# A change to a kernel

A Trainium2 kernel in Tile. Each change is traced through the code before it is run; then its result is given, and at the end why.

## The inputs

From the reference program:

~~~python
D_MODEL = 1024
BATCH = 1
SEQ = 512
DEPTH = 1
PLE_DIM = 256
ATTN_HEADS = 8
ATTN_KV_HEADS = 2
ATTN_HEAD_DIM = 64
ATTN_GROUPS = ATTN_HEADS // ATTN_KV_HEADS
WINDOW = 128
ATTN_BLOCK = 128
ROPE_THETA = 10000.0
DN_HEADS = 4
DN_HEAD_DIM = 128
DN_CONV = 4
DN_CHUNK = 64
D_FF = 4 * D_MODEL
EPS = 1e-6
ATTN_Q = ATTN_HEADS * ATTN_HEAD_DIM
ATTN_KV = ATTN_KV_HEADS * ATTN_HEAD_DIM
DN_W = DN_HEADS * DN_HEAD_DIM
MIX_WIDTH = ATTN_Q + DN_W
SPLIT_SIZES = (ATTN_Q, ATTN_KV, ATTN_KV, DN_W, DN_W, DN_W, DN_W, DN_HEADS, DN_HEADS)
D_IN = sum(SPLIT_SIZES)
CONV_CH = 3 * DN_W
RET_HEADS = 4
RET_DK = 128
RET_DV = 256
RET_CHUNK = 128
DIFF_HEADS = 4
DIFF_DK = 128
DIFF_DV = 256
Q_BLOCK = 128
N_GROUPS = 4
EXPERTS_PER_GROUP = 8
N_EXPERTS = 32
TOP_K = 2
D_EXPERT = 512
MOE_BLOCK = 128
RET_QK = 512
RET_V = 1024
DIFF_QK = 1024
DIFF_V = 1024
IN_OFFSETS = (512, 1024, 2048, 3072, 4096, 5120, 6144, 7168)
D_IN_2 = 8192
_drawn_inputs = setup_inputs
def setup_inputs(seed=0):
    out = dict(first_inputs(seed))
    for name, value in second_inputs(seed + 1).items():
        if name != "x":
            out[name + "_2"] = value
    return out
def setup_inputs(seed=0):
    import zlib
    import numpy as np
    out = dict(_drawn_inputs(seed))
    spreads = {}
    factors = {'sinks': 4.029,
     'norm_ple': 12.241,
     'lam_k2_2': 2.759,
     'diff_norm_2': 3.633,
     'b_router_expert_2': 3.697,
     'norm_final_2': 8.466,
     'b_router_group_2': 3.398}
    for name, (base, spread) in spreads.items():
        noise = np.random.default_rng([zlib.crc32(name.encode()), seed]).standard_normal(out[name].shape)
        drawn = base * np.exp(spread * noise) if base else spread * noise
        out[name] = __import__('jax').numpy.asarray(drawn.astype(out[name].dtype))
    for name, factor in factors.items():
        out[name] = (out[name] * factor).astype(out[name].dtype)
    return out
~~~

## The kernel

This version passes the check below. Parts that the changes do not touch are left out, as marked.

~~~python
from contextlib import ExitStack
import numpy as np
import concourse.bass as bass
import concourse.tile as tile
from concourse import mybir
from concourse._compat import with_exitstack
F32 = mybir.dt.float32
F32R = mybir.dt.float32r
I32 = mybir.dt.int32
AF = mybir.ActivationFunctionType
ALU = mybir.AluOpType
AX = mybir.AxisListType
PSUM = bass.MemoryType.PSUM
P = 128
S = 512
NT = S // P
D = 1024
KT = D // P
EPS = 1e-6
NEG = -1e30
NE = 32
DE = 512
BASE = 64
NSLOT = 2 * BASE + 512
BIG = 4096.0
_VECS = [("g_mix", 8), ("g_mlp", 8), ("g_ple", 8), ("g_fin", 8), ("g_mix2", 8), ("g_ffn2", 8),
         ("dn_norm", 1), ("diff_norm", 2), ("c", 8), ("conv", 48), ("lam", 4), ("sinks", 8),
         ("a_log", 16), ("dt_bias", 16), ("b_ada", 48), ("b_rt", 36)]
_VOFF = {}
# ... lines 30 to 33 left out
NVEC = _n
_CONSTS0 = [("ident", 128)]
_CONSTS1 = [("madd", 128), ("lev", 7 * 128), ("utri", 128), ("sel_last", 128), ("mask_s", 256)]
_CONSTSR = [("cos1", 512), ("sin1", 512)]
# ... lines 38 to 40 left out
def _offsets(spec):
    off, n = {}, 0
    for k, w in spec:
        off[k] = (n, w)
        n += w
    return off, n
_GROUPS = {"c0": _CONSTS0, "c1": _CONSTS1, "cr": _CONSTSR, "c3": _CONSTS3, "c2": _CONSTS2}
_COFF = {g: _offsets(spec) for g, spec in _GROUPS.items()}
_CGRP = {k: g for g, spec in _GROUPS.items() for k, _ in spec}
# ... lines 50 to 82 left out
    slots = np.concatenate([np.arange(BASE), np.arange(BASE + 512)]).astype(f32)
# ... lines 84 to 92 left out
def _wt(w):
    k, n = w.shape
    return np.ascontiguousarray(w.reshape(k // P, P, n // P, P).transpose(1, 2, 0, 3)).reshape(P, -1)
def _col(v):
    return v.reshape(-1, P).T
def _bc(v):
    v = np.asarray(v).reshape(1, -1)
    return np.broadcast_to(v, (P, v.shape[1]))
def _pack(I):
    A = {}
    I = {k: np.asarray(v) for k, v in I.items()}
# ... lines 104 to 123 left out
    rq, rk, rv, rg, dq, dk, dv, gr, gd = np.split(w2, [512, 1024, 2048, 3072, 4096, 5120, 6144, 7168], axis=1)
    parts = []
# ... lines 126 to 159 left out
    v["a_log"] = _bc(np.tile(I["a_log"][0], 4))
    v["dt_bias"] = _bc(np.tile(I["dt_bias"][0], 4))
# ... lines 162 to 168 left out
class K:
    def __init__(self, ctx, tc, T, out, dbg=None):
        self.out = out
        self.ctx, self.tc, self.nc, self.T = ctx, tc, tc.nc, T
        self.dbg = dbg or (lambda name, ap: None)
        self.cp = ctx.enter_context(tc.tile_pool(name="cp", bufs=1))
        self.ps = ctx.enter_context(tc.tile_pool(name="ps", bufs=4, space=PSUM))
        self.right = ctx.enter_context(ExitStack())
        self.wp = self.right.enter_context(self.pool("wp", "right"))
        self.hp = self.right.enter_context(self.pool("hp", "right"))
    def pool(self, name, side=None):
        return self.tc.tile_pool(name=name, bufs=1, side=side, reuse_waits="tile")
    def acc(self, name="acc"):
        return self.ps.tile([P, 512], F32, name=name, tag="acc", bufs=3)
    def pt(self, name="pt"):
        return self.ps.tile([P, 512], F32, name=name, tag="pt", bufs=4)
    def v(self, name, i=0, n=1):
        o = _VOFF[name][0]
        return self.vecs[:, o + i:o + i + n]
    def c(self, name, a=0, b=None):
        g = _CGRP[name]
        o, w = _COFF[g][0][name]
        return self.ct[g][:, o + a:o + (w if b is None else b)]
    def load_consts(self, pool, g):
        self.ct[g] = pool.tile([P, _COFF[g][1]], F32, name="ct_" + g)
        self.nc.scalar.dma_start(self.ct[g], self.T[g])
    def split(self, hi, lo, src, scale=None):
        nc = self.nc
        if scale is None:
            nc.scalar.activation(hi, src, AF.Copy)
            nc.vector.tensor_sub(lo, src, hi.bitcast(F32))
        else:
            nc.scalar.activation(hi, src, AF.Identity, scale=scale)
            nc.vector.scalar_tensor_tensor(lo, src, scale, hi.bitcast(F32), op0=ALU.mult, op1=ALU.subtract)
    def wchunk(self, ap):
        nc = self.nc
        raw = self.wp.tile([P, 1024], F32, name="wraw", bufs=4)
        hi = self.wp.tile([P, 1024], F32R, name="whi", bufs=3)
        lo = self.wp.tile([P, 1024], F32R, name="wlo", bufs=3)
        nc.sync.dma_start(raw, ap)
        self.split(hi, lo, raw)
        return hi, lo
    def wtile(self, name, i):
        return self.wchunk(self.T[name][:, i * 1024:(i + 1) * 1024])
    def mm3(self, ps, w, uh, ul, off=0, start=True, stop=True):
        nc = self.nc
        hi, lo = w
        n = len(uh)
        for k in range(n):
            ws = slice(off + k * P, off + (k + 1) * P)
            nc.tensor.matmul(ps, hi[:, ws], uh[k], start=(start and k == 0), stop=False)
            nc.tensor.matmul(ps, hi[:, ws], ul[k], start=False, stop=False)
            nc.tensor.matmul(ps, lo[:, ws], uh[k], start=False, stop=(stop and k == n - 1))
    def rsqrt(self, pool, src, m, scale, name):
        nc = self.nc
        ms = pool.tile([P, m], F32, name=name + "_ms", tag="rs_ms", bufs=2)
        r = pool.tile([P, m], F32, name=name + "_r", tag="rs_r", bufs=2)
        t = pool.tile([P, m], F32, name=name + "_t", tag="rs_t", bufs=2)
        o = pool.tile([P, m], F32, name=name, tag=name, bufs=1)
        nc.vector.tensor_scalar(ms, src, float(scale), EPS, op0=ALU.mult, op1=ALU.add)
        nc.scalar.activation(r, ms, AF.Ln)
        nc.scalar.activation(r, r, AF.Exp, scale=-0.5)
# ... lines 231 to 234 left out
        return o
    def rowsum(self, ps, acc):
        for j in range(NT):
            self.nc.tensor.matmul(ps[:, j:j + 1], acc[:, j * P:(j + 1) * P], self.ones[:, :1], start=True, stop=True)
    def rowbc(self, ps, col, n=NT):
        for j in range(n):
            self.nc.tensor.matmul(ps[:, j * P:(j + 1) * P], col[:, j:j + 1].to_broadcast([P, P]),
                                  self.c("ident"), start=True, stop=True)
    def transposes(self, ps, srcs, ident=None):
        for j, s in enumerate(srcs):
            self.nc.tensor.transpose(ps[:, j * P:(j + 1) * P], s, ident if ident is not None else self.c("ident"))
    def consts_in(self):
        nc, T = self.nc, self.T
        self.vecs = self.cp.tile([P, NVEC], F32, name="vecs")
        nc.scalar.dma_start(self.vecs, T["vecs"])
        self.ct = {}
        self.load_consts(self.cp, "c0")
        self.ones = self.cp.tile([P, P], F32, name="ones")
        nc.gpsimd.memset(self.ones, 1.0)
    def u_tiles(self):
        t = [[self.hp.tile([P, S], F32R, name=f"u{i}", tag="u", bufs=16) for i in range(KT)] for _ in range(2)]
        return t
    def first(self):
        nc, tc, T = self.nc, self.tc, self.T
        self.hT = [self.hp.tile([P, S], F32, name=f"hT{k}") for k in range(KT)]
        for k in range(KT):
            nc.scalar.dma_start(self.hT[k], T["xT"][:, k * S:(k + 1) * S])
        self.mod = self.cp.tile([P, 48], F32, name="modT")
        self.w_rt = self.hp.tile([P, KT * 36], F32, name="w_rt")
# ... lines 264 to 272 left out
    def norm_begin(self, gname, ap):
        nc = self.nc
        tmp = lambda n: ap.tile([P, S], F32, name=n, tag="tmp", bufs=6)
        uh, ul = self.u_tiles()
        ss = ap.tile([P, S], F32, name="ss")
# ... lines 278 to 283 left out
        ps = self.pt("ps_ss")
# ... lines 285 to 288 left out
        rb = ap.tile([P, S], F32, name="rb")
        nc.scalar.activation(rb, pb, AF.Copy)
        return uh, ul, rb
    def mixer1(self):
        nc, tc, T = self.nc, self.tc, self.T
        with ExitStack() as es:
            ap = es.enter_context(self.pool("m1"))
            tmp = lambda n, w=S: ap.tile([P, w], F32, name=n, tag="tmp", bufs=6)
            big = lambda n: ap.tile([P, S], F32, name=n, tag="g", bufs=10)
# ... lines 298 to 300 left out
            qkv = {n: ap.tile([P, 4, S], F32, name=n) for n in ("kT", "qT")}
            vb = ap.tile([P, 4, NT, P], F32, name="vb")
            gb = ap.tile([P, NT, 8], F32, name="gb")
# ... lines 304 to 306 left out
            def tile_(n):
                ps = self.acc()
                self.mm3(ps, self.wtile("w_in", n), uh, ul)
                return ps
# ... lines 311 to 315 left out
                nc.tensor.transpose(pg[:, c * 8:(c + 1) * 8], t8[0:8, c * P:(c + 1) * P], self.c("ident")[0:8, 0:8])
            nc.vector.tensor_copy(gb, pg[:, :32].rearrange("p (c x) -> p c x", c=NT))
            G = self.gates(ap, gb)
            def conv(ps, ch, dst):
                xp = tmp("xp", S + 3)
                nc.gpsimd.memset(xp[:, 0:3], 0.0)
                nc.vector.tensor_mul(xp[:, 3:], ps, rb)
                y = tmp("cy")
                cw = lambda j: self.v("conv", ch * 4 + j)
                nc.scalar.activation(y, xp[:, 0:S], AF.Identity, scale=cw(0))
                for j in range(1, 4):
                    nc.vector.scalar_tensor_tensor(y, xp[:, j:j + S], cw(j), y, op0=ALU.mult, op1=ALU.add)
                nc.scalar.activation(dst, y, AF.Silu)
# ... lines 329 to 389 left out
    def gates(self, ap, gb):
        nc = self.nc
        t = lambda n: ap.tile([P, NT, 4], F32, name=n)
# ... lines 393 to 395 left out
        nc.scalar.activation(beta, b_, AF.Exp, scale=-1.0)
# ... lines 397 to 401 left out
        nc.scalar.activation(y, y, AF.Exp, scale=-1.0)
# ... lines 403 to 416 left out
        gc = ap.tile([P, 16], F32, name="gc")
# ... lines 418 to 420 left out
        dl = ap.tile([P, 16], F32, name="dlast")
        nc.scalar.activation(dl, pl[:, 0:16], AF.Exp)
        kd = ap.tile([P, 16], F32, name="kdec")
        nc.vector.tensor_sub(kd, pl[:, 0:16], gc)
        nc.scalar.activation(kd, kd, AF.Exp)
        eg = ap.tile([P, 16], F32, name="egc")
        nc.scalar.activation(eg, gc, AF.Exp)
        bf = beta.rearrange("p c h -> p (c h)")
        be = ap.tile([P, 16], F32, name="begc")
        nc.vector.tensor_mul(be, bf, eg)
        return dict(beta=bf, gc=gc, dl=dl, kd=kd, be=be)
    def delta(self, ap, kT, qT, vb, G, z, dh, dl, big, tmp):
        nc = self.nc
        H = 4
        r4 = lambda t: t.rearrange("p (h c) -> p h c", h=H)
        bch = lambda cols: cols.unsqueeze(2).to_broadcast([P, H, P])
        S_ = None
        oT = [big("oT") for _ in range(H)]
        ident4 = self.c("ident").unsqueeze(1).to_broadcast([P, H, P])
        for c in range(NT):
            sl = slice(c * P, (c + 1) * P)
            w = lambda n, b=1: ap.tile([P, H, P], F32, name=n, bufs=b)
            x = lambda n: ap.tile([P, H, P], F32, name=n, tag="dw", bufs=6)
# ... lines 444 to 472 left out
            nc.vector.tensor_mul(kb, r4(pk2), bch(col("be")))
            nc.vector.tensor_mul(kd, r4(pk2), bch(col("kd")))
            lv = lambda i: self.c("lev", i * P, (i + 1) * P).unsqueeze(1).to_broadcast([P, H, P])
            U = w("U", 2)
# ... lines 477 to 483 left out
            for i in range(1, 7):
# ... lines 485 to 489 left out
                A = x("A")
# ... lines 491 to 503 left out
                U = U2
# ... lines 505 to 530 left out
            if c < NT - 1:
# ... lines 532 to 541 left out
                S_ = S2
# ... lines 543 to 556 left out
    def sliding(self, ap, akT, aqT, avT, dh, dl):
# ... lines 558 to 561 left out
        v = ap.tile([P, NT, P], F32, name="av")
        nc.scalar.activation(v, pv.rearrange("p (c d) -> p c d", c=NT), AF.Copy)
        col = lambda n: ap.tile([P, 4], F32, name=n, bufs=2)
        for n in range(NT):
# ... lines 566 to 569 left out
            for g in range(2):
# ... lines 571 to 573 left out
                s = ap.tile([P, 4, 256], F32, name="as", bufs=2)
# ... lines 575 to 591 left out
                for kt in range(nk // P):
                    pp = self.pt("pap")
                    self.transposes(pp, [s[:, i, kt * P:(kt + 1) * P] for i in range(4)])
                    pT = ap.tile([P, 512], F32, name="apT", tag="tmp", bufs=6)
# ... lines 596 to 603 left out
    def mlp(self):
        nc, tc, T = self.nc, self.tc, self.T
        with ExitStack() as es:
            ap = es.enter_context(self.pool("mlp"))
            uh, ul, rb = self.norm_begin("g_mlp", ap)
            sc = ap.tile([P, KT], F32, name="silu_c")
            nc.scalar.activation(sc, self.v("c", 0, KT), AF.Silu)
            pm = self.ps.tile([P, 512], F32, name="pmod", tag="pmod", bufs=1)
            def ada(j):
                acc = ap.tile([P, D], F32, name="adac", bufs=2)
                for kk in range(KT // 2):
                    raw = ap.tile([P, 2 * D], F32, name="adaw", bufs=2)
# ... lines 616 to 629 left out
            for c in range(4):
                ah, al = [], []
                for i in range(KT):
# ... lines 633 to 635 left out
                    t = ap.tile([P, S], F32, name="relu", tag="tmp", bufs=6)
                    nc.vector.scalar_tensor_tensor(t, ps, 0.0, rb, op0=ALU.max, op1=ALU.mult)
                    nc.scalar.activation(t, t, AF.Square)
                    h = ap.tile([P, S], F32R, name="ah", tag="act", bufs=20)
                    l = ap.tile([P, S], F32R, name="al", tag="act", bufs=20)
# ... lines 641 to 653 left out
    def ple(self):
        nc, tc, T = self.nc, self.tc, self.T
        with ExitStack() as es:
            ap = es.enter_context(self.pool("ple"))
            p = ap.tile([P, 2 * S], F32, name="pT")
            nc.scalar.dma_start(p, T["pT"])
            p2 = [ap.tile([P, 2 * S], F32R, name=f"p_{i}") for i in range(2)]
# ... lines 661 to 663 left out
            tmp = lambda n: ap.tile([P, S], F32, name=n, tag="tmp", bufs=6)
            s1 = ap.tile([P, S], F32, name="s1")
            s2 = ap.tile([P, S], F32, name="s2")
# ... lines 667 to 688 left out
            m = ap.tile([P, NT], F32, name="m2")
# ... lines 690 to 694 left out
            for r in (r1, r2):
                pb = self.pt("ps_rb")
                self.rowbc(pb, r)
                t = ap.tile([P, S], F32, name="rb12", bufs=2)
                nc.scalar.activation(t, pb, AF.Copy)
                rbs.append(t)
            gm = ap.tile([P, KT], F32, name="gm")
# ... lines 702 to 719 left out
    def rope_tables(self):
        nc = self.nc
        self.load_consts(self.p2, "c3")
        self.cs = self.p2.tile([P, S], F32, name="cs2")
        self.sn = self.p2.tile([P, S], F32, name="sn2")
        with ExitStack() as es:
            ap = es.enter_context(self.pool("rt"))
            pos = ap.tile([P, S], I32, name="pos")
            nc.scalar.dma_start(pos, self.T["pos"])
            a = ap.tile([P, S], F32, name="ang")
            q = ap.tile([P, S], F32, name="turns")
# ... lines 731 to 748 left out
    def mixer2(self):
        nc, tc, T = self.nc, self.tc, self.T
        uh, ul = self.u2
        H = 4
        scale = float(128.0 ** -0.5)
        with ExitStack() as es:
            ap = es.enter_context(self.pool("m2"))
            tmp = lambda n: ap.tile([P, S], F32, name=n, tag="tmp", bufs=6)
            big = lambda n: ap.tile([P, S], F32, name=n, tag="g", bufs=8)
            outs = lambda: [[ap.tile([P, S], F32R, name=f"o{i}", tag="o", bufs=16) for i in range(KT)]
                            for _ in range(2)]
            col = lambda n, m=4: ap.tile([P, m], F32, name=n, bufs=2)
            merged = [ap.tile([P, S], F32, name=f"mg{k}") for k in range(KT)]
            pos = [0]
            def tile_():
                ps = self.acc()
                self.mm3(ps, self.wtile("w_in2", pos[0]), uh, ul)
                pos[0] += 1
                return ps
            def values(name):
                ws = [self.wtile("w_in2", pos[0] + i) for i in range(2)]
                pos[0] += 2
                v = ap.tile([P, NT, 256], F32, name=name, tag="v", bufs=2)
# ... lines 772 to 784 left out
            def rope(name):
                ps = tile_()
                rot = tmp("rot")
                nc.scalar.activation(rot[0:64, :], ps[64:128, :], AF.Copy)
                nc.scalar.activation(rot[64:128, :], ps[0:64, :], AF.Copy)
                o = big(name)
                nc.vector.tensor_mul(o, ps, self.cs)
                nc.gpsimd.tensor_mul(rot, rot, self.sn)
                nc.vector.tensor_add(o, o, rot)
                return o
# ... lines 795 to 821 left out
            lp = ap.tile([P, 2], F32, name="lamp")
# ... lines 823 to 825 left out
            ls = ap.tile([P, 2], F32, name="lams")
            le = ap.tile([P, 2], F32, name="lame")
# ... lines 828 to 832 left out
            nlam = ap.tile([P, 1], F32, name="nlam")
            nc.vector.tensor_sub(nlam, lp[:, 1:2], lp[:, 0:1])
            nc.vector.tensor_scalar_add(nlam, nlam, -0.2)
            dnw = ap.tile([P, 2], F32, name="dnw")
            nc.vector.tensor_scalar_mul(dnw, self.v("diff_norm", 0, 2), 0.8)
            oh, ol = outs()
            for h in range(H):
# ... lines 840 to 842 left out
                aT = ap.tile([P, NT, S], F32, name="aT", tag="aT", bufs=2)
# ... lines 844 to 869 left out
            def project(name, first):
                for n in range(KT):
                    g = tmp("gate")
                    nc.scalar.activation(g, tile_(), AF.Sigmoid)
                    ps = self.acc()
                    self.mm3(ps, self.wtile(name, n), oh, ol)
                    if first:
                        nc.vector.tensor_mul(merged[n], g, ps)
                    else:
                        nc.vector.tensor_mul(g, g, ps)
                        nc.vector.tensor_add(merged[n], merged[n], g)
            project("w_diff_o", True)
            oh, ol = outs()
            for h in range(H):
# ... lines 884 to 890 left out
                sT = ap.tile([P, NT, S], F32, name="sT", tag="aT", bufs=2)
# ... lines 892 to 907 left out
            for n in range(KT):
                ps = self.acc()
                self.mm3(ps, self.wtile("w_out", n), oh, ol)
                nc.vector.scalar_tensor_tensor(self.hT[n], ps, g1[:, n:n + 1], self.hT[n], op0=ALU.mult, op1=ALU.add)
            for k in range(KT):
                self.dbg(f"x1_{k}", self.hT[k])
    def moe(self):
        nc, tc, T = self.nc, self.tc, self.T
        with ExitStack() as es:
            self.mo = es.enter_context(self.pool("mo"))
            dp = es.enter_context(tc.tile_pool(name="dram", bufs=1, space=bass.MemoryType.DRAM))
            self.h2d = dp.tile([S, D], F32, name="h2d")
            self.yd = dp.tile([2 * S, D], F32, name="yd")
            self.x1 = self.mo.tile([P, NT, D], F32, name="x1r")
            self.xg = [self.mo.tile([P, D], F32, name=f"xg{i}") for i in range(3)]
            for t in self.xg:
                nc.gpsimd.memset(t, 0.0)
            self.load_consts(self.mo, "c2")
            pre = es.enter_context(self.pool("pre"))
            self.wring = dict(raw=[pre] * 3, pair=[pre])
            self.nchunk = 0
            with ExitStack() as sc:
                rp = sc.enter_context(self.pool("route"))
                self.norm_rows(rp)
                self.route(rp)
                self.rows_x1()
            self.right.close()
            with ExitStack() as rs:
                rg = rs.enter_context(self.pool("ring", "right"))
                self.wring["raw"].append(rg)
                self.wring["pair"] += [rg] * 5
                for e in range(NE):
                    self.expert(e)
            self.final(es)
    def norm_rows(self, ap):
        nc = self.nc
        sp = lambda n: self.hp.tile([P, S], F32, name=n, tag="u", bufs=16)
        ss = sp("ss")
        for k in range(KT):
            sq = ss if k == 0 else sp("sq")
            nc.scalar.activation(sq, self.hT[k], AF.Square)
            if k:
                nc.gpsimd.tensor_add(ss, ss, sq)
        ps = self.pt("ps_ss")
        self.rowsum(ps, ss)
        r = self.rsqrt(ap, ps[:, :NT], NT, 1.0 / D, "r_ffn")
        pb = self.pt("ps_rb")
        self.rowbc(pb, r)
        gm = ap.tile([P, KT], F32, name="gm")
        sh2, sc2 = self.mod[:, 3 * KT:4 * KT], self.mod[:, 4 * KT:5 * KT]
        nc.vector.scalar_tensor_tensor(gm, sc2, 1.0, self.v("g_ffn2", 0, KT), op0=ALU.add, op1=ALU.mult)
        self.h2T = [sp(f"h2T{k}") for k in range(KT)]
        pl = self.ps.tile([P, 512], F32, name="plog", tag="pmod", bufs=1)
        for k in range(KT):
            h = self.h2T[k]
            nc.vector.scalar_tensor_tensor(h, self.hT[k], gm[:, k:k + 1], pb, op0=ALU.mult, op1=ALU.mult)
            nc.scalar.activation(h, h, AF.Identity, bias=sh2[:, k:k + 1])
            self.dbg(f"hf_{k}", h)
        for t in range(NT):
            for k in range(KT):
                nc.tensor.matmul(pl[:, t * 36:(t + 1) * 36], self.h2T[k][:, t * P:(t + 1) * P],
                                 self.w_rt[:, k * 36:(k + 1) * 36], start=(k == 0), stop=(k == KT - 1))
        self.lg = ap.tile([P, NT, 36], F32, name="lg")
        nc.vector.tensor_add(self.lg, pl[:, :NT * 36].rearrange("p (t x) -> p t x", t=NT),
                             self.v("b_rt", 0, 36).unsqueeze(1).to_broadcast([P, NT, 36]))
        for t in range(NT):
            for b in range(2):
                row = sp("h2row")
                pp = self.acc("ph2")
                self.transposes(pp, [self.h2T[4 * b + k][:, t * P:(t + 1) * P] for k in range(4)])
                nc.scalar.activation(row, pp, AF.Copy)
                nc.scalar.dma_start(self.h2d[t * P:(t + 1) * P, b * 512:(b + 1) * 512], row)
    def rows_x1(self):
        nc = self.nc
        for t in range(NT):
            for b in range(2):
                pp = self.acc("px1")
                self.transposes(pp, [self.hT[4 * b + k][:, t * P:(t + 1) * P] for k in range(4)])
                nc.scalar.activation(self.x1[:, t, b * 512:(b + 1) * 512], pp, AF.Copy)
    def route(self, ap):
        nc = self.nc
        V = nc.vector
        n = [0]
        def t(*shape):
            n[0] += 1
            return ap.tile([P] + list(shape), F32, name=f"rt{n[0]}")
# ... lines 994 to 1010 left out
        em, es = t(NT, 4, 8), t(NT, 8)
# ... lines 1012 to 1015 left out
        mi = ap.tile([P, NT, 8], mybir.dt.uint32, name="mi")
# ... lines 1017 to 1050 left out
        V.tensor_scalar(ne, tot, float(BASE), None, op0=ALU.is_gt)
        for i in range(1, 4):
            V.scalar_tensor_tensor(ne, tot, float(BASE + i * P), ne, op0=ALU.is_gt, op1=ALU.add)
        self.nex = self.mo.tile([1, NE], I32, name="nex")
# ... lines 1055 to 1061 left out
        for a in range(2 * NT):
            rh = ap.tile([P, NSLOT], F32, name="rh", bufs=2)
# ... lines 1064 to 1069 left out
        mo = self.mo
        self.ix, self.ia = [mo.tile([P, 5, NE], I32, name=x) for x in ("ix", "ia")]
        self.iw = mo.tile([P, 5, NE], F32, name="iw")
        for i, m in ((0, 4), (1, 1)):
            v = pb[i][:, :m * 96].rearrange("p (b f e) -> p b f e", b=m, f=3)
            bs = slice(4 * i, 4 * i + m)
            V.tensor_scalar_add(self.ix[:, bs], v[:, :, 0, :], BIG)
            V.tensor_scalar_add(self.ia[:, bs], v[:, :, 1, :], BIG)
            V.tensor_copy(self.iw[:, bs], v[:, :, 2, :])
    def echunk(self, e, c):
        nc = self.nc
        i = self.nchunk
        self.nchunk += 1
        rp, pp = self.wring["raw"], self.wring["pair"]
        rp, pp = rp[i % len(rp)], pp[i % len(pp)]
        nr, npair = self.wring["raw"].count(rp), self.wring["pair"].count(pp)
        raw = rp.tile([P, 2048], F32, name="eraw", bufs=nr)
        nc.sync.dma_start(raw, self.T["w_exp"][e, :, c, :])
        hi = pp.tile([P, 2048], F32R, name="ehi", bufs=npair)
        lo = pp.tile([P, 2048], F32R, name="elo", bufs=npair)
        for a in (0, 1024):
            self.split(hi[:, a:a + 1024], lo[:, a:a + 1024], raw[:, a:a + 1024])
        return hi, lo
    def gather(self, xg, idx, n):
        self.nc.gpsimd.indirect_dma_start(
            out=xg[0:n, :], out_offset=None, in_=self.h2d[:, :],
            in_offset=bass.IndirectOffsetOnAxis(ap=idx, axis=0), bounds_check=S - 1, oob_is_err=False)
    def scatter(self, y, idx, n):
        st = self.nc.gpsimd.indirect_dma_start(
            out=self.yd[:, :], out_offset=bass.IndirectOffsetOnAxis(ap=idx, axis=0), in_=y[0:n, :],
            in_offset=None, bounds_check=2 * S - 1, oob_is_err=False)
        return st
    def expert(self, e):
        nc, mo = self.nc, self.mo
        W = [self.echunk(e, c) for c in range(6)]
        tmp = lambda n: mo.tile([P, 512], F32, name=n, tag="etmp", bufs=4)
        xT_ = lambda n: mo.tile([P, KT, P], F32R, name=n, tag="xT", bufs=2)
        aT_ = lambda n: mo.tile([P, 4, P], F32R, name=n, tag="eaT", bufs=2)
        y_ = lambda: mo.tile([P, D], F32, name="ey", bufs=2)
        xg = self.xg[e % 2]
        self.gather(xg, self.ix[0:BASE, 0, e:e + 1], BASE)
        B2 = slice(BASE, P)
        B1 = slice(0, BASE)
        idb = self.c("ident")[B1, B1]
        def side(dst, ps, m):
            v = ps[:, :m * BASE].rearrange("p (k s) -> p k s", k=m)
            nc.scalar.activation(dst[:, :, B1], v, AF.Copy)
            nc.vector.tensor_sub(dst[:, :, B2], v, dst[:, :, B1].bitcast(F32))
        px = self.pt("pxT")
        for k in range(KT):
            nc.tensor.transpose(px[:, k * BASE:(k + 1) * BASE], xg[B1, k * P:(k + 1) * P], idb)
        xT = xT_("xT")
        side(xT, px, KT)
        hs = []
        for m in range(2):
            ps = self.acc("ph")
            for k in range(KT):
                w = W[2 * m + k // 4]
                ws = slice((k % 4) * 512, (k % 4 + 1) * 512)
                nc.tensor.matmul(ps, xT[:, k, :], w[0][:, ws], start=(k == 0), stop=False)
                nc.tensor.matmul(ps, xT[:, k, :], w[1][:, ws], start=False, stop=(k == KT - 1))
            h = tmp("eh")
            nc.scalar.activation(h[B1], ps[B2], AF.Copy)
            nc.vector.tensor_add(h[B1], h[B1], ps[B1])
            hs.append(h)
        nc.scalar.activation(hs[0][B1], hs[0][B1], AF.Silu)
        nc.gpsimd.tensor_mul(hs[0][B1], hs[0][B1], hs[1][B1])
        pa = self.pt("paT")
        for k in range(4):
            nc.tensor.transpose(pa[:, k * BASE:(k + 1) * BASE], hs[0][B1, k * P:(k + 1) * P], idb)
        aT = aT_("eaT")
        side(aT, pa, 4)
        y = y_()
        iw = self.iw[:, 0, e:e + 1]
        for b in range(2):
            ps = self.acc("py")
            for k in range(4):
                w = W[4 + k // 2]
                ws = slice((k % 2) * 1024 + b * 512, (k % 2) * 1024 + (b + 1) * 512)
                nc.tensor.matmul(ps, aT[:, k, :], w[0][:, ws], start=(k == 0), stop=False)
                nc.tensor.matmul(ps, aT[:, k, :], w[1][:, ws], start=False, stop=(k == 3))
            t = tmp("ey2")
            nc.scalar.activation(t[B1], ps[B2], AF.Identity, scale=iw[B2])
            nc.vector.scalar_tensor_tensor(y[B1, b * 512:(b + 1) * 512], ps[B1], iw[B1], t[B1], op0=ALU.mult,
                                           op1=ALU.add)
        self.scatter(y, self.ia[0:BASE, 0, e:e + 1], BASE)
        rv = nc.values_load(self.nex[0:1, e:e + 1], min_val=0, max_val=4)
        with self.tc.If(rv > 0):
            with self.tc.For_i(0, rv, 1) as blk:
                ii = mo.tile([P, 2], I32, name="ii")
                wc = mo.tile([P, 1], F32, name="wc")
                fl = lambda a: a.rearrange("p b e -> p (b e)")[:, bass.ds(blk * NE + (NE + e), 1)]
                nc.vector.tensor_copy(ii[:, 0:1], fl(self.ix))
                nc.vector.tensor_copy(ii[:, 1:2], fl(self.ia))
                nc.vector.tensor_copy(wc, fl(self.iw))
                xg = self.xg[2]
                self.gather(xg, ii[:, 0:1], P)
                xh, xl = xT_("xTh"), xT_("xTl")
                for b in range(2):
                    px = self.pt("pxT2")
                    self.transposes(px, [xg[:, (4 * b + k) * P:(4 * b + k + 1) * P] for k in range(4)])
                    v = px.rearrange("p (k s) -> p k s", k=4)
                    self.split(xh[:, 4 * b:4 * b + 4, :], xl[:, 4 * b:4 * b + 4, :], v)
                hs = []
                for m in range(2):
                    ps = self.acc("ph2")
                    for k in range(KT):
                        w = W[2 * m + k // 4]
                        ws = slice((k % 4) * 512, (k % 4 + 1) * 512)
                        nc.tensor.matmul(ps, xh[:, k, :], w[0][:, ws], start=(k == 0), stop=False)
                        nc.tensor.matmul(ps, xl[:, k, :], w[0][:, ws], start=False, stop=False)
                        nc.tensor.matmul(ps, xh[:, k, :], w[1][:, ws], start=False, stop=(k == KT - 1))
                    hs.append(ps)
                s = tmp("es2")
                nc.scalar.activation(s, hs[0], AF.Silu)
                nc.vector.tensor_mul(s, s, hs[1])
                pa = self.pt("paT2")
                self.transposes(pa, [s[:, k * P:(k + 1) * P] for k in range(4)])
                ah, al = aT_("eaTh"), aT_("eaTl")
                self.split(ah, al, pa.rearrange("p (k s) -> p k s", k=4))
                y = y_()
                for b in range(2):
                    ps = self.acc("py2")
                    for k in range(4):
                        w = W[4 + k // 2]
                        ws = slice((k % 2) * 1024 + b * 512, (k % 2) * 1024 + (b + 1) * 512)
                        nc.tensor.matmul(ps, ah[:, k, :], w[0][:, ws], start=(k == 0), stop=False)
                        nc.tensor.matmul(ps, al[:, k, :], w[0][:, ws], start=False, stop=False)
                        nc.tensor.matmul(ps, ah[:, k, :], w[1][:, ws], start=False, stop=(k == 3))
                    nc.vector.tensor_scalar_mul(y[:, b * 512:(b + 1) * 512], ps, wc)
                self.scatter(y, ii[:, 1:2], P)
    def final(self, es):
        nc, T = self.nc, self.T
        ap = es.enter_context(self.pool("fin", "right"))
        nf = ap.tile([P, D], F32, name="nfrow")
        nc.scalar.dma_start(nf, T["rows"])
        g2 = ap.tile([P, D], F32, name="g2row")
        for b in range(2):
            pg = self.pt("pg2")
            self.rowbc(pg, self.mod[:, 5 * KT + 4 * b:5 * KT + 4 * b + 4], 4)
            nc.scalar.activation(g2[:, b * 512:(b + 1) * 512], pg, AF.Copy)
        yv = self.yd[:, :].rearrange("(t p k) d -> t p (k d)", p=P, k=2)
        for t in range(NT):
            y = ap.tile([P, 2 * D], F32, name="yrow", bufs=4)
            nc.sync.dma_start(y, yv[t])
            a = y[:, 0:D]
            nc.vector.tensor_add(a, a, y[:, D:])
            nc.gpsimd.tensor_mul(a, a, g2)
            nc.vector.tensor_add(a, a, self.x1[:, t, :])
            ss = ap.tile([P, 1], F32, name="fss", bufs=2)
            nc.scalar.activation(y[:, D:], a, AF.Square, accum_out=ss)
            r = self.rsqrt(ap, ss, 1, 1.0 / D, f"r_out{t}")
            nc.vector.scalar_tensor_tensor(a, a, r, nf, op0=ALU.mult, op1=ALU.mult)
            nc.scalar.dma_start(self.out[t * P:(t + 1) * P, :], a)
@with_exitstack
def kernel_body(ctx, tc, T, out, dbg=None, stop=None):
    k = K(ctx, tc, T, out, dbg)
    k.consts_in()
    k.first()
def kernel(**inputs):
    import concourse.bacc as bacc
    from concourse.bass_utils import run_bass_kernel_spmd
    arrays = {"in_" + k: v for k, v in _pack(inputs).items()}
    nc = bacc.Bacc("TRN2", target_bir_lowering=False, num_devices=1)
    T = {k[3:]: nc.dram_tensor(k, a.shape, mybir.dt.from_np(a.dtype), kind="ExternalInput").ap()
         for k, a in arrays.items()}
    out = nc.dram_tensor("out_0", (S, D), F32, kind="ExternalOutput").ap()
    with tile.TileContext(nc) as tc:
        kernel_body(tc, T, out)
    r = run_bass_kernel_spmd(nc, [arrays], core_ids=[0])
    return np.asarray(r.results[0]["out_0"]).reshape(1, S, D)
~~~

## The check

Each version is built for the chip and then run in the instruction-level simulator with its race detector on. The run must end, and the outputs must be finite and agree with the reference within bounds. A version can fail by a data race, a semaphore race, a deadlock, NaN or inf, wrong values, a read of memory that it has not written, or a refusal by the build. The simulator fills memory that was never written with NaN and refuses most reads of bytes that still belong to an earlier tile. Tile gives a tile its slot at its first write; tiles of one tag take their slots in the order in which the code first writes them, while other ready work may be reordered; a deadlock over slots is found when the kernel is built. The race detector takes semaphore waits and drains, with what follows from them, as order. Queue order serves between TensorE's matmuls and transposes, except in the row-tile case below; on another engine it does not order a compute instruction's write after an earlier compute instruction's read, whatever the distance. It also counts as data races, when nothing orders them, two engines on one PSUM bank and 32-partition quadrant, reads included; two matmuls from different row tiles of one tiling mode into one bank and quadrant; and two Pool instructions in which different Q7 cores both read or both write the same 16 partitions, the cores being counted from each operand's start partition. A wait on an engine's compute instruction covers its earlier compute instructions. Most reads of SBUF or PSUM bytes last written under another tensor's name are refused, padding included.

## Change 1, to the kernel above

~~~diff
--- before.py
+++ after.py
@@ -914,31 +914,64 @@
     def moe(self):
         nc, tc, T = self.nc, self.tc, self.T
         with ExitStack() as es:
-            self.mo = es.enter_context(self.pool("mo"))
+            mo = self.mo = es.enter_context(self.pool("mo"))
             dp = es.enter_context(tc.tile_pool(name="dram", bufs=1, space=bass.MemoryType.DRAM))
             self.h2d = dp.tile([S, D], F32, name="h2d")
             self.yd = dp.tile([2 * S, D], F32, name="yd")
-            self.x1 = self.mo.tile([P, NT, D], F32, name="x1r")
-            self.xg = [self.mo.tile([P, D], F32, name=f"xg{i}") for i in range(3)]
+            self.x1 = mo.tile([P, NT, D], F32, name="x1r")
+            self.xg = [mo.tile([P, D], F32, name=f"xg{i}") for i in range(2)]
             for t in self.xg:
                 nc.gpsimd.memset(t, 0.0)
-            self.load_consts(self.mo, "c2")
             pre = es.enter_context(self.pool("pre"))
-            self.wring = dict(raw=[pre] * 3, pair=[pre])
-            self.nchunk = 0
+            self.seq = [(0, c) for c in range(4)]
+            for e in range(NE):
+                self.seq += [(e + 1, c) for c in range(4)] if e + 1 < NE else []
+                self.seq += [(e, c) for c in (4, 5)]
+            self.rawp = [pre] * 4
+            self.raws, self.pairs, self.W = [], [], {}
+            for _ in range(4):
+                self.eload()
             with ExitStack() as sc:
                 rp = sc.enter_context(self.pool("route"))
+                self.load_consts(rp, "c2")
                 self.norm_rows(rp)
                 self.route(rp)
                 self.rows_x1()
             self.right.close()
             with ExitStack() as rs:
+                post = rs.enter_context(self.pool("post"))
                 rg = rs.enter_context(self.pool("ring", "right"))
-                self.wring["raw"].append(rg)
-                self.wring["pair"] += [rg] * 5
-                for e in range(NE):
-                    self.expert(e)
+                self.pairp = [rg] * 5 + [post]
+                self.axp = [rg, post]
+                self.experts()
             self.final(es)
+    def eload(self):
+        i = len(self.raws)
+        if i < len(self.seq):
+            e, c = self.seq[i]
+            pool = self.rawp[i % len(self.rawp)]
+            raw = pool.tile([P, 2048], F32, name="eraw", bufs=self.rawp.count(pool))
+            self.nc.sync.dma_start(raw, self.T["w_exp"][e, :, c, :])
+            self.raws.append(raw)
+    def econv(self):
+        nc = self.nc
+        i = len(self.pairs)
+        if i == len(self.seq):
+            return
+        pool = self.pairp[i % len(self.pairp)]
+        n = self.pairp.count(pool)
+        hi = pool.tile([P, 2048], F32R, name="ehi", bufs=n)
+        lo = pool.tile([P, 2048], F32R, name="elo", bufs=n)
+        raw = self.raws[i]
+        cut = 1664
+        for a in (0, 1024):
+            nc.scalar.activation(hi[:, a:a + 1024], raw[:, a:a + 1024], AF.Copy)
+            b = min(a + 1024, cut)
+            nc.vector.tensor_sub(lo[:, a:b], raw[:, a:b], hi[:, a:b].bitcast(F32))
+        nc.gpsimd.tensor_sub(lo[:, cut:], raw[:, cut:], hi[:, cut:].bitcast(F32))
+        self.pairs.append((hi, lo))
+        self.W[self.seq[i]] = (hi, lo)
+        self.eload()
     def norm_rows(self, ap):
         nc = self.nc
         sp = lambda n: self.hp.tile([P, S], F32, name=n, tag="u", bufs=16)
@@ -1076,20 +1109,6 @@
             V.tensor_scalar_add(self.ix[:, bs], v[:, :, 0, :], BIG)
             V.tensor_scalar_add(self.ia[:, bs], v[:, :, 1, :], BIG)
             V.tensor_copy(self.iw[:, bs], v[:, :, 2, :])
-    def echunk(self, e, c):
-        nc = self.nc
-        i = self.nchunk
-        self.nchunk += 1
-        rp, pp = self.wring["raw"], self.wring["pair"]
-        rp, pp = rp[i % len(rp)], pp[i % len(pp)]
-        nr, npair = self.wring["raw"].count(rp), self.wring["pair"].count(pp)
-        raw = rp.tile([P, 2048], F32, name="eraw", bufs=nr)
-        nc.sync.dma_start(raw, self.T["w_exp"][e, :, c, :])
-        hi = pp.tile([P, 2048], F32R, name="ehi", bufs=npair)
-        lo = pp.tile([P, 2048], F32R, name="elo", bufs=npair)
-        for a in (0, 1024):
-            self.split(hi[:, a:a + 1024], lo[:, a:a + 1024], raw[:, a:a + 1024])
-        return hi, lo
     def gather(self, xg, idx, n):
         self.nc.gpsimd.indirect_dma_start(
             out=xg[0:n, :], out_offset=None, in_=self.h2d[:, :],
@@ -1099,105 +1118,148 @@
             out=self.yd[:, :], out_offset=bass.IndirectOffsetOnAxis(ap=idx, axis=0), in_=y[0:n, :],
             in_offset=None, bounds_check=2 * S - 1, oob_is_err=False)
         return st
-    def expert(self, e):
+    def experts(self):
         nc, mo = self.nc, self.mo
-        W = [self.echunk(e, c) for c in range(6)]
+        B1, B2 = slice(0, BASE), slice(BASE, P)
+        idb = self.c("ident")[B1, B1]
         tmp = lambda n: mo.tile([P, 512], F32, name=n, tag="etmp", bufs=4)
-        xT_ = lambda n: mo.tile([P, KT, P], F32R, name=n, tag="xT", bufs=2)
-        aT_ = lambda n: mo.tile([P, 4, P], F32R, name=n, tag="eaT", bufs=2)
-        y_ = lambda: mo.tile([P, D], F32, name="ey", bufs=2)
-        xg = self.xg[e % 2]
-        self.gather(xg, self.ix[0:BASE, 0, e:e + 1], BASE)
-        B2 = slice(BASE, P)
-        B1 = slice(0, BASE)
-        idb = self.c("ident")[B1, B1]
+        st = {}
         def side(dst, ps, m):
             v = ps[:, :m * BASE].rearrange("p (k s) -> p k s", k=m)
             nc.scalar.activation(dst[:, :, B1], v, AF.Copy)
             nc.vector.tensor_sub(dst[:, :, B2], v, dst[:, :, B1].bitcast(F32))
-        px = self.pt("pxT")
-        for k in range(KT):
-            nc.tensor.transpose(px[:, k * BASE:(k + 1) * BASE], xg[B1, k * P:(k + 1) * P], idb)
-        xT = xT_("xT")
-        side(xT, px, KT)
-        hs = []
-        for m in range(2):
-            ps = self.acc("ph")
+        def fetch(e):
+            xg = self.xg[e % 2]
+            self.gather(xg, self.ix[B1, 0, e:e + 1], BASE)
+            px = self.pt("pxT")
             for k in range(KT):
-                w = W[2 * m + k // 4]
-                ws = slice((k % 4) * 512, (k % 4 + 1) * 512)
-                nc.tensor.matmul(ps, xT[:, k, :], w[0][:, ws], start=(k == 0), stop=False)
-                nc.tensor.matmul(ps, xT[:, k, :], w[1][:, ws], start=False, stop=(k == KT - 1))
-            h = tmp("eh")
-            nc.scalar.activation(h[B1], ps[B2], AF.Copy)
-            nc.vector.tensor_add(h[B1], h[B1], ps[B1])
-            hs.append(h)
-        nc.scalar.activation(hs[0][B1], hs[0][B1], AF.Silu)
-        nc.gpsimd.tensor_mul(hs[0][B1], hs[0][B1], hs[1][B1])
-        pa = self.pt("paT")
-        for k in range(4):
-            nc.tensor.transpose(pa[:, k * BASE:(k + 1) * BASE], hs[0][B1, k * P:(k + 1) * P], idb)
-        aT = aT_("eaT")
-        side(aT, pa, 4)
-        y = y_()
-        iw = self.iw[:, 0, e:e + 1]
-        for b in range(2):
-            ps = self.acc("py")
+                nc.tensor.transpose(px[:, k * BASE:(k + 1) * BASE], xg[B1, k * P:(k + 1) * P], idb)
+            xT = mo.tile([P, KT, P], F32R, name="xT", bufs=2)
+            side(xT, px, KT)
+            st[e] = dict(xT=xT)
+        def a_mm(e):
+            hs = []
+            for m in range(2):
+                ps = self.acc("ph")
+                for k in range(KT):
+                    w = self.W[e, 2 * m + k // 4]
+                    ws = slice((k % 4) * 512, (k % 4 + 1) * 512)
+                    nc.tensor.matmul(ps, st[e]["xT"][:, k, :], w[0][:, ws], start=(k == 0), stop=False)
+                    nc.tensor.matmul(ps, st[e]["xT"][:, k, :], w[1][:, ws], start=False, stop=(k == KT - 1))
+                h = tmp("eh")
+                nc.scalar.activation(h[B1], ps[B2], AF.Copy)
+                nc.vector.tensor_add(h[B1], h[B1], ps[B1])
+                if m == 0:
+                    nc.scalar.activation(h[B1], h[B1], AF.Silu)
+                hs.append(h)
+            nc.vector.tensor_mul(hs[0][B1], hs[0][B1], hs[1][B1])
+            st[e]["a"] = hs[0]
+        def a_tr(e):
+            pa = self.pt("paT")
             for k in range(4):
-                w = W[4 + k // 2]
-                ws = slice((k % 2) * 1024 + b * 512, (k % 2) * 1024 + (b + 1) * 512)
-                nc.tensor.matmul(ps, aT[:, k, :], w[0][:, ws], start=(k == 0), stop=False)
-                nc.tensor.matmul(ps, aT[:, k, :], w[1][:, ws], start=False, stop=(k == 3))
-            t = tmp("ey2")
-            nc.scalar.activation(t[B1], ps[B2], AF.Identity, scale=iw[B2])
-            nc.vector.scalar_tensor_tensor(y[B1, b * 512:(b + 1) * 512], ps[B1], iw[B1], t[B1], op0=ALU.mult,
-                                           op1=ALU.add)
-        self.scatter(y, self.ia[0:BASE, 0, e:e + 1], BASE)
-        rv = nc.values_load(self.nex[0:1, e:e + 1], min_val=0, max_val=4)
-        with self.tc.If(rv > 0):
-            with self.tc.For_i(0, rv, 1) as blk:
-                ii = mo.tile([P, 2], I32, name="ii")
-                wc = mo.tile([P, 1], F32, name="wc")
-                fl = lambda a: a.rearrange("p b e -> p (b e)")[:, bass.ds(blk * NE + (NE + e), 1)]
-                nc.vector.tensor_copy(ii[:, 0:1], fl(self.ix))
-                nc.vector.tensor_copy(ii[:, 1:2], fl(self.ia))
-                nc.vector.tensor_copy(wc, fl(self.iw))
-                xg = self.xg[2]
-                self.gather(xg, ii[:, 0:1], P)
-                xh, xl = xT_("xTh"), xT_("xTl")
-                for b in range(2):
-                    px = self.pt("pxT2")
-                    self.transposes(px, [xg[:, (4 * b + k) * P:(4 * b + k + 1) * P] for k in range(4)])
-                    v = px.rearrange("p (k s) -> p k s", k=4)
-                    self.split(xh[:, 4 * b:4 * b + 4, :], xl[:, 4 * b:4 * b + 4, :], v)
-                hs = []
-                for m in range(2):
-                    ps = self.acc("ph2")
-                    for k in range(KT):
-                        w = W[2 * m + k // 4]
-                        ws = slice((k % 4) * 512, (k % 4 + 1) * 512)
-                        nc.tensor.matmul(ps, xh[:, k, :], w[0][:, ws], start=(k == 0), stop=False)
-                        nc.tensor.matmul(ps, xl[:, k, :], w[0][:, ws], start=False, stop=False)
-                        nc.tensor.matmul(ps, xh[:, k, :], w[1][:, ws], start=False, stop=(k == KT - 1))
-                    hs.append(ps)
-                s = tmp("es2")
-                nc.scalar.activation(s, hs[0], AF.Silu)
-                nc.vector.tensor_mul(s, s, hs[1])
-                pa = self.pt("paT2")
-                self.transposes(pa, [s[:, k * P:(k + 1) * P] for k in range(4)])
-                ah, al = aT_("eaTh"), aT_("eaTl")
-                self.split(ah, al, pa.rearrange("p (k s) -> p k s", k=4))
-                y = y_()
-                for b in range(2):
-                    ps = self.acc("py2")
-                    for k in range(4):
-                        w = W[4 + k // 2]
-                        ws = slice((k % 2) * 1024 + b * 512, (k % 2) * 1024 + (b + 1) * 512)
-                        nc.tensor.matmul(ps, ah[:, k, :], w[0][:, ws], start=(k == 0), stop=False)
-                        nc.tensor.matmul(ps, al[:, k, :], w[0][:, ws], start=False, stop=False)
-                        nc.tensor.matmul(ps, ah[:, k, :], w[1][:, ws], start=False, stop=(k == 3))
-                    nc.vector.tensor_scalar_mul(y[:, b * 512:(b + 1) * 512], ps, wc)
-                self.scatter(y, ii[:, 1:2], P)
+                nc.tensor.transpose(pa[:, k * BASE:(k + 1) * BASE], st[e]["a"][B1, k * P:(k + 1) * P], idb)
+            aT = mo.tile([P, 4, P], F32R, name="eaT", bufs=3)
+            side(aT, pa, 4)
+            st[e]["aT"] = aT
+        def b_mm(e):
+            aT = st[e]["aT"]
+            y = mo.tile([P, D], F32, name="ey", bufs=2)
+            iw = self.iw[:, 0, e:e + 1]
+            for b in range(2):
+                ps = self.acc("py")
+                for k in range(4):
+                    w = self.W[e, 4 + k // 2]
+                    ws = slice((k % 2) * 1024 + b * 512, (k % 2) * 1024 + (b + 1) * 512)
+                    nc.tensor.matmul(ps, aT[:, k, :], w[0][:, ws], start=(k == 0), stop=False)
+                    nc.tensor.matmul(ps, aT[:, k, :], w[1][:, ws], start=False, stop=(k == 3))
+                t = tmp("ey2")
+                nc.scalar.activation(t[B1], ps[B2], AF.Identity, scale=iw[B2])
+                nc.vector.scalar_tensor_tensor(y[B1, b * 512:(b + 1) * 512], ps[B1], iw[B1], t[B1], op0=ALU.mult,
+                                               op1=ALU.add)
+            self.scatter(y, self.ia[B1, 0, e:e + 1], BASE)
+        ax = [p.tile([P, 4 * 512], F32, name="ax") for p in self.axp]
+        def slot_col(table, blk, e, dst):
+            nc.vector.tensor_copy(dst, table.rearrange("p b e -> p (b e)")[:, bass.ds(blk * NE + (NE + e), 1)])
+        def parts(m, n, bufs):
+            out = [mo.tile([P, m, P], F32R, name=n + x, tag=n, bufs=bufs) for x in "hl"]
+            return out
+        def x_a(e):
+            rv = nc.values_load(self.nex[0:1, e:e + 1], min_val=0, max_val=4)
+            st[e]["rv"] = rv
+            with self.tc.If(rv > 0):
+                with self.tc.For_i(0, rv, 1) as blk:
+                    ii = mo.tile([P, 1], I32, name="ii")
+                    slot_col(self.ix, blk, e, ii)
+                    xg = mo.tile([P, D], F32, name="ey", bufs=2)
+                    nc.gpsimd.memset(xg, 0.0)
+                    self.gather(xg, ii[:, 0:1], P)
+                    xh, xl = parts(KT, "xT", 2)
+                    for b in range(2):
+                        px = self.pt("pxT2")
+                        self.transposes(px, [xg[:, (4 * b + k) * P:(4 * b + k + 1) * P] for k in range(4)])
+                        v = px.rearrange("p (k s) -> p k s", k=4)
+                        self.split(xh[:, 4 * b:4 * b + 4, :], xl[:, 4 * b:4 * b + 4, :], v)
+                    hs = []
+                    for m in range(2):
+                        ps = self.acc("ph2")
+                        for k in range(KT):
+                            w = self.W[e, 2 * m + k // 4]
+                            ws = slice((k % 4) * 512, (k % 4 + 1) * 512)
+                            nc.tensor.matmul(ps, xh[:, k, :], w[0][:, ws], start=(k == 0), stop=False)
+                            nc.tensor.matmul(ps, xl[:, k, :], w[0][:, ws], start=False, stop=False)
+                            nc.tensor.matmul(ps, xh[:, k, :], w[1][:, ws], start=False, stop=(k == KT - 1))
+                        hs.append(ps)
+                    s = tmp("es2")
+                    nc.scalar.activation(s, hs[0], AF.Silu)
+                    nc.vector.tensor_mul(s, s, hs[1])
+                    pa = self.pt("paT2")
+                    self.transposes(pa, [s[:, k * P:(k + 1) * P] for k in range(4)])
+                    nc.vector.tensor_copy(ax[e % 2][:, bass.ds(blk * 512, 512)], pa)
+        def x_b(e):
+            with self.tc.If(st[e]["rv"] > 0):
+                with self.tc.For_i(0, st[e]["rv"], 1) as blk:
+                    ii = mo.tile([P, 1], I32, name="ii")
+                    wc = mo.tile([P, 1], F32, name="wc")
+                    slot_col(self.ia, blk, e, ii)
+                    slot_col(self.iw, blk, e, wc)
+                    s = tmp("es2")
+                    nc.vector.tensor_copy(s, ax[e % 2][:, bass.ds(blk * 512, 512)])
+                    ah, al = parts(4, "eaT", 3)
+                    self.split(ah, al, s.rearrange("p (k s) -> p k s", k=4))
+                    y = mo.tile([P, D], F32, name="ey", bufs=2)
+                    for b in range(2):
+                        ps = self.acc("py2")
+                        for k in range(4):
+                            w = self.W[e, 4 + k // 2]
+                            ws = slice((k % 2) * 1024 + b * 512, (k % 2) * 1024 + (b + 1) * 512)
+                            nc.tensor.matmul(ps, ah[:, k, :], w[0][:, ws], start=(k == 0), stop=False)
+                            nc.tensor.matmul(ps, al[:, k, :], w[0][:, ws], start=False, stop=False)
+                            nc.tensor.matmul(ps, ah[:, k, :], w[1][:, ws], start=False, stop=(k == 3))
+                        nc.vector.tensor_scalar_mul(y[:, b * 512:(b + 1) * 512], ps, wc)
+                    self.scatter(y, ii[:, 0:1], P)
+        fetch(0)
+        self.econv()
+        self.econv()
+        for e in range(NE + 1):
+            if e < NE:
+                self.econv()
+                self.econv()
+                a_mm(e)
+            if e:
+                self.econv()
+                self.econv()
+            if e < NE:
+                x_a(e)
+            if e:
+                b_mm(e - 1)
+            if e < NE:
+                a_tr(e)
+            if e + 1 < NE:
+                self.econv()
+                self.econv()
+                fetch(e + 1)
+            if e:
+                x_b(e - 1)
     def final(self, es):
         nc, T = self.nc, self.T
         ap = es.enter_context(self.pool("fin", "right"))
~~~

### Trace

1. The diff, hunk by hunk.
- `moe`: `xg` drops from 3 tiles to 2; `c2` moves from pool `mo` to pool `route`; `pre` now holds 4 `eraw` slots; `self.seq` fixes the chunk order; new pool `post`; `pairp = [rg]*5 + [post]`; `axp = [rg, post]`.
- `eload`/`econv`: raw loads run four chunks ahead; tags `ehi`/`elo` have 5 slots in `rg` and 1 in `post`; `lo[:, 1664:]` goes to GpSimd.
- `echunk` is removed.
- `experts`: stages `fetch`, `a_mm`, `a_tr`, `b_mm`, `x_a`, `x_b`; tags `xT` (2), `eaT` (3), `ey` (2), `etmp` (4), `acc` (3), `pt` (4); new `ax` tiles of [128, 2048] fp32; a software-pipelined driver loop.

2. The order in `seq`. Positions 0-3 are (0,0..3). Then e=0 adds (1,0..3) at 4-7 and (0,4),(0,5) at 8, 9. e=1 adds (2,0..3) at 10-13 and (1,4),(1,5) at 14, 15. In general (e,0..3) sits at 6e-2..6e+1 for e≥1, and (e,4..5) at 6e+8, 6e+9 for e≤30. (31,4..5) sits at 190, 191. The total is 192 = 32×6.

3. Does every `self.W[...]` lookup exist when traced? Count the `econv` calls.
- Prologue: positions 0, 1.
- e=0: 2, 3, then `a_mm(0)` needs 0-3, present. `x_a(0)`, `a_tr(0)`, then 4, 5, `fetch(1)`.
- e=1: 6, 7, `a_mm(1)` needs 4-7, present. Then 8, 9, `x_a(1)`, `b_mm(0)` needs 8, 9, present. Then 10, 11, `fetch(2)`, `x_b(0)`.
- e=2: 12, 13, `a_mm(2)`, 14, 15, `x_a(2)`, `b_mm(1)`, 16, 17, `x_b(1)`.
- e=31: 186, 187 = (31,2),(31,3), `a_mm(31)`, 188, 189 = (30,4),(30,5). e=32: 190, 191, `b_mm(31)`, `x_b(31)`.
All keys are set before use.

4. Pair slots. Position i goes to `post` when i%6 = 5, otherwise to `rg`. With 5 slots in `rg` and 1 in `post`, at most six pairs live, and a new pair needs some earlier pair of the same pool released. Does any conversion wait on a reader that is traced after something needing that conversion?
- e=1: `rg` holds 0-4, `post` holds 5. Positions 6, 7 need two of 0-3 free. Their last readers are `a_mm(0)` and `x_a(0)`, both traced earlier. Positions 8, 9 take the other two. `rg` now holds 4, 6, 7, 8, 9.
- `x_a(1)` reads 4-7. Position 10 (`rg`) needs one of 4, 6, 7 and position 11 (`post`) needs 5. All are released after `x_a(1)`, which precedes them.
- `x_b(0)` reads 8, 9, still live.
- e=2: `rg` holds 8, 9, 10 plus two free, so 12, 13 fit. 14, 15 need 8, 9, released by `x_b(0)` in trip 1. 16 needs one of 10, 12, 13, and 17 (`post`) needs 11; all of these end at `x_a(2)`.
- The pattern repeats with period six. Each pair waits only on a reader traced before it, so the six slots suffice exactly.

5. Raw slots. Four `eload` calls fill `eraw` slots before `route`. Each later load i+4 is issued at the end of `econv` i, whose three engines are the last readers of raw i. No cycle arises here.

6. Tag `xT`, `bufs=2`. `parts(KT, "xT", 2)` inside `x_a(e)` needs both slots at once, since `xh` and `xl` feed the same matmul group. Which outer `xT` tile is live? `fetch(e)` wrote one, last read in `a_mm(e)`, traced before `x_a(e)`. `fetch(e+1)` is traced after `x_a(e)`, and tiles of one tag are first written in code order. Both slots are therefore free for the loop body. The tile from `fetch(e+1)` then lives across `x_b(e-1)`, which does not use this tag.

7. Tag `eaT`, `bufs=3`. At `x_b(e-1)` the tile of `a_tr(e)` is live until `b_mm(e)`; that of `a_tr(e-1)` was released by `b_mm(e-1)`. One outer tile plus `ah`, `al` makes 3, which equals the count. At `x_a(e)` one `eaT` tile is live and none is asked for.

8. Tags `etmp`, `ey`, `acc`, `pt`. `a_mm(e)` takes two `etmp`; `hs[1]` ends at the multiply and `hs[0]` lives to `a_tr(e)`. `x_a` adds one, `b_mm` two short ones: at most 3 of 4. `ey` in `x_a` is one tile per trip beside at most one pending scatter. `x_a` holds two `acc` of 3 and no outer `acc` or `pt` tile spans an `If`.

9. Who writes the `x_a` gather tile before the transposes? With `oob_is_err=False` skipped rows stay unwritten, and `nc.gpsimd.memset(xg, 0.0)` covers all 128×1024 under the new name first. `fetch` uses `self.xg[e % 2]`, both zeroed in `moe`.

10. `ax[e % 2]`. `x_a(e)` writes columns blk×512 for blk < rv ≤ 4, so at most column 2047, inside 2048. `x_b(e)` reads the same ranges with the same `rv`. Can `x_a(e+2)` overwrite first? `x_b(e)` is traced at the end of trip e+1 and `x_a(e+2)` in trip e+2, on one tile whose accesses Tile tracks. With rv = 0 neither side runs. `rv` is loaded in `x_a(e)` and reused one trip later, so two values are live; the Trainium skill does not say whether such a value survives an `If` block.

11. `econv` columns. a=0: `hi[0:1024]`, `lo[0:1024]`. a=1024: `hi[1024:2048]`, b=1664, `lo[1024:1664]`. GpSimd writes `lo[1664:2048]`. Coverage is complete, and all GpSimd operands are SBUF from partition 0. Its output dtype is float32r; the Trainium skill does not say whether GpSimd may write that dtype. This stays an open risk.

12. Numerics. `pa` is copied in fp32 through `ax` and `s` before `self.split`, giving the same values as splitting `pa`. Silu moves earlier but still follows the add. The multiply moves to VectorE with both inputs starting at partition 0. `ii` now holds `ix` in `x_a` and `ia` in `x_b`, and the scatter uses `ii[:, 0:1]` from `ia`, the right table.

13. `c2` in pool `route`. In the printed lines after `route` closes only `self.c("ident")` (group `c0`) is read. The contents of `_CONSTS2` and its readers in `route` are left out.

14. Space per partition. Route phase: `pre` goes from 24+16 = 40 KiB to 32 KiB, and `xg` loses 4 KiB, so it shrinks. Expert phase: raw 32, pairs 96, `ax` 16, `x1` 16, `xg` 8, `xT` 8, `eaT` 6, `ey` 8, `etmp` 8, tables about 2, giving 200 KiB, plus `cp` with `ident` 0.5, `ones` 0.5, `vecs` 243×4 = 972 B, `mod` 192 B: about 202.3 KiB. The usable figure is about 208 KiB, leaving over 5 KiB. `final`: `mo` 56, `pre` 32, `fin` about 41, well inside.

15. Weighing. No printed line yields a certain fault: keys, slot counts and first writes all close. Possible faults, in order met: a build refusal over the GpSimd float32r write, the reused `rv`, or the tight SBUF total; then a slot deadlock, as pairs and `eaT` are exact fits. The riskiest new access is the read of `ax[e % 2]` in `x_b`, closed by the `tensor_copy` into the same `bass.ds(blk * 512, 512)` in `x_a` under the same `rv`. The forecast is a pass.

Verdict before the run: it passes the check (chance of passing: 62 in 100).

### Result

The version passed the check.

## Why change 1 passed

A near version deadlocked:

~~~text
DeadlockException: Deadlock detected!
Tile eaTh_11200 (needed by I-11181, BassTileConditionalBlock from kernel.py::1219) is waiting for a slot of tag 'eaT' of pool 'mo' (bufs=2); only 1 of that tag's slots is held (by eaT_11145), but this control-flow block can't start until as many are free as its body uses.
Tile ehi_11296 (needed by I-11298, InstActivation from kernel.py::968) is waiting for a slot of tag 'ehi' (without tag= or offset=, a tile's tag is its name) of pool 'ring' (bufs=5); all of that tag's slots are held by ehi_10985, ehi_10994, ehi_11148, ehi_11236, ehi_11245.
[cut]
~~~

From that version to this one:

~~~diff
--- before.py
+++ after.py
@@ -1159,5 +1159,5 @@
             for k in range(4):
                 nc.tensor.transpose(pa[:, k * BASE:(k + 1) * BASE], st[e]["a"][B1, k * P:(k + 1) * P], idb)
-            aT = mo.tile([P, 4, P], F32R, name="eaT", bufs=2)
+            aT = mo.tile([P, 4, P], F32R, name="eaT", bufs=3)
             side(aT, pa, 4)
             st[e]["aT"] = aT
@@ -1181,6 +1181,6 @@
         def slot_col(table, blk, e, dst):
             nc.vector.tensor_copy(dst, table.rearrange("p b e -> p (b e)")[:, bass.ds(blk * NE + (NE + e), 1)])
-        def parts(src, m, n):
-            out = [mo.tile([P, m, P], F32R, name=n + x, tag=n, bufs=2) for x in "hl"]
+        def parts(m, n, bufs):
+            out = [mo.tile([P, m, P], F32R, name=n + x, tag=n, bufs=bufs) for x in "hl"]
             return out
         def x_a(e):
@@ -1194,5 +1194,5 @@
                     nc.gpsimd.memset(xg, 0.0)
                     self.gather(xg, ii[:, 0:1], P)
-                    xh, xl = parts(xg, KT, "xT")
+                    xh, xl = parts(KT, "xT", 2)
                     for b in range(2):
                         px = self.pt("pxT2")
@@ -1225,5 +1225,5 @@
                     s = tmp("es2")
                     nc.vector.tensor_copy(s, ax[e % 2][:, bass.ds(blk * 512, 512)])
-                    ah, al = parts(s, 4, "eaT")
+                    ah, al = parts(4, "eaT", 3)
                     self.split(ah, al, s.rearrange("p (k s) -> p k s", k=4))
                     y = mo.tile([P, D], F32, name="ey", bufs=2)
~~~

The tightest place is tag `eaT` in pool `mo`. The driver traces `a_tr(e)` before `x_b(e - 1)`, and the tile that `a_tr(e)` writes is last read by `b_mm(e)` in the next trip, so it holds one slot across the `If` of `x_b(e - 1)`. That body takes two more tiles of the tag, `ah` and `al`, which feed one matmul group.

The rule comes from the message: a control-flow block "can't start until as many are free as its body uses". The count needed is 1 + 2 = 3, and it is met by `name="eaT", bufs=3` in `a_tr` and `parts(4, "eaT", 3)` in `x_b`.

The near version had `bufs=2` in `a_tr` and in the body of `parts`. Its message shows `eaTh_11200` waiting with one slot held by `eaT_11145`, leaving one free where two are used. The holder's reader `b_mm(e)` needs chunks (e,4) and (e,5), whose `ehi` slots are likely those that `x_b(e - 1)` still has to read; this fits the second line, `ehi_11296` waiting on five held slots in `ring`.

Tag `xT` holds with 2 because its outer tile is last read in `a_mm(e)` and `fetch(e + 1)` is traced after `x_a(e)`. The original kernel held with 2 because `aT` was last read before its `If`. Chip behaviour: not run.

The trace in hindsight. Step 7 decided it: one outer `eaT` tile plus `ah`, `al` equals 3 slots, the count whose lack deadlocked the near version. Steps 4 and 6 closed the other exact fits. One count in step 14 is false: the printed widths of `_VECS` sum to 235, not 243, so `vecs` takes 235×4 = 940 B, not 972 B, and the total is about 202.1 KiB; the conclusion that it fits stands.

Step 13 rested on left-out lines (`_CONSTS2`, `route`); step 14 estimated the tables and took the 208 KiB figure from a skill page.

The pass settles, for the build and the simulator only, three doubts: the GpSimd write of float32r in step 11 is accepted, `rv` reused in `x_b` after an `If` (step 10) builds and leaves the outputs right on these inputs (the result does not show whether any `rv` was above 0), and the SBUF total of step 14 fits.

To carry over. When a change pipelines stages so that a tile stays live across an `If` or `For_i` block, count for each tag the outer tiles whose last reader comes after the block, add the other tiles of that tag that the body uses, and check the sum against `bufs`.
